# A change to a kernel

A Trainium2 kernel in raw Bass. Each change is traced through the code before it is run; then its result is given, and at the end why.

## The inputs

From the reference program:

~~~python
D_MODEL = 2048
BATCH = 1
SEQ = 256
DEPTH = 2
DEC_BATCH = 8
DEC_SEQ = 1
PAST_LEN = 2048
PAGE_SIZE = 128
N_EVEN = (DEPTH + 1) // 2
N_ODD = DEPTH // 2
N_HEADS = 16
HEAD_DIM = 96
KV_HEADS = 4
HPG = N_HEADS // KV_HEADS
ATT_W = N_HEADS * HEAD_DIM
KVW = 2 * KV_HEADS * HEAD_DIM
CMP_BLOCK = 32
SEL_BLOCK = 64
SEL_RATIO = SEL_BLOCK // CMP_BLOCK
TOP_K = 16
WINDOW = 512
SEL_QBLK = 32
WIN_QBLK = 128
ROPE_THETA = 10000.0
SCALE = HEAD_DIM ** -0.5
FORCE = 1e9
NEG = -1e30
CONV_CH = D_MODEL // 4
CONV_W = 31
POOL_CH = D_MODEL // 4
POOL_WINDOWS = (2, 4, 8, 16)
POOL_GROUPS = len(POOL_WINDOWS)
POOL_GC = POOL_CH // POOL_GROUPS
POOL_STATE = max(POOL_WINDOWS) - 1
SGU_CH = D_MODEL - POOL_CH
SGU_GROUPS = 4
SGU_GC = SGU_CH // SGU_GROUPS
CHUNK = 128
D_FF = 4 * D_MODEL
ALPHA = (2 * DEPTH) ** 0.25
BETA = (8 * DEPTH) ** -0.25
LN_EPS = 1e-5
EVEN_IN = ATT_W + 3 * KVW + 3 * N_HEADS + 2 * CONV_CH
EVEN_CAT = ATT_W + CONV_CH
ODD_IN = POOL_CH + 2 * SGU_CH
~~~

The reference program's inputs, by name, type and shape:

~~~text
x_prompt: float32 [1, 256, 2048]
x_sample: float32 [8, 1, 2048]
cache_cmp_kv: float32 [1, 160, 128, 2, 4, 96]
cache_sel_kv: float32 [1, 160, 128, 2, 4, 96]
cache_win_kv: float32 [1, 8, 512, 2, 4, 96]
state_conv: float32 [1, 8, 30, 512]
state_pool: float32 [1, 8, 15, 512]
page_table: int32 [8, 16]
w_in_even: float32 [1, 2048, 4912]
w_out_even: float32 [1, 2048, 2048]
cmp_pe_k: float32 [1, 32, 96]
cmp_pe_v: float32 [1, 32, 96]
cmp_w_k: float32 [1, 96, 96]
cmp_w_v: float32 [1, 96, 96]
conv_w: float32 [1, 31, 512]
conv_b: float32 [1, 512]
conv_ln_g: float32 [1, 512]
conv_ln_b: float32 [1, 512]
w_in_odd: float32 [1, 2048, 3584]
w_out_odd: float32 [1, 2048, 2048]
pool_w: float32 [1, 4, 128, 128]
pool_scale: float32 [1, 512]
sgu_ln_g: float32 [1, 1536]
sgu_ln_b: float32 [1, 1536]
sgu_w: float32 [1, 4, 128, 128]
sgu_b: float32 [1, 4, 128]
mlp_w1: float32 [2, 2048, 8192]
mlp_w2: float32 [2, 8192, 2048]
ln_mix_g: float32 [2, 2048]
ln_mix_b: float32 [2, 2048]
ln_ffn_g: float32 [2, 2048]
ln_ffn_b: float32 [2, 2048]
~~~

## The kernel

This version passes the check below. Parts that the changes do not touch are left out, as marked.

~~~python
import numpy as np
import concourse.bass as bass
from concourse import mybir
from concourse.alu_op_type import AluOpType as ALU
from contextlib import ExitStack
from collections import namedtuple
from itertools import islice
F32 = mybir.dt.float32
F32R = mybir.dt.float32r
I32 = mybir.dt.int32
ACT = mybir.ActivationFunctionType
AX = mybir.AxisListType
D = 2048
SEQ = 256
NB = 8
NT = SEQ + NB
KT = D // 128
HEADS, HD, KVH = 16, 96, 4
HPG = HEADS // KVH
ATT = HEADS * HD
KVW = 2 * KVH * HD
KW = KVH * HD
PAGES = 16
# ... lines 24 to 32 left out
G_EIN, G_EOUT, G_MLP0, G_OIN, G_OOUT, G_MLP1, G_END = 0, 10, 14, 46, 53, 57, 89
# ... lines 34 to 49 left out
kq0 kq1 kq2 kq3 vq0 vq1 vq2 vq3 vq4 v0 v1 v2 v3 v4 v_used o_half o_row
ln_norm ln_x z_sum z_mean z_cent z_sq z_hi z_edge z_part z_tot z_norm x_fin gb_done ev_done od_done y_init
glu_done conv_sum conv_mean conv_sq conv_var conv_sig conv_y conv_z
pk_prod pk_mm pk_copied pk_mm2 pk_copied2 cv_blk sc_mm sc_read gexp gcexp gp_done q_rot
t_mm t_cp s_mm s_read s_max p_exp pv_mm o_read
cat_src cat_hi cat_tr otok_done relu_done sq_done hh_done hid_ready
# ... lines 56 to 58 left out
def build(nc, io):
    with ExitStack() as ctx:
        base = nc.sbuf_base + (-nc.sbuf_base) % 32
        room = (nc.sbuf_usable_end - base) // 128 * 128 - 128
        ctx.enter_context(nc.sbuf_tensor("whole_buffer", [128, room // 4], F32))
        class Region:
            def __init__(self, start, end):
                self.next, self.end, self.at = start, end, {}
            def __call__(self, name, shape, dt=F32):
# ... lines 68 to 70 left out
                self.at[name] = self.next
                self.next += size + (-size) % 32
                assert self.next <= self.end, (name, "over by", self.next - self.end)
                return nc.alloc_sbuf_tensor_at(name, shape, dt, offset=base + self.at[name])
        new = Region(0, room)
        const = new("const", [128, NCONST])
        param = new("param", [128, NPARAM])
        x = new("x", [128, KT, NT])
        stage = new("stage", [128, 4, NT])
        mean = new("mean", [128, NT])
        rstd = new("rstd", [128, NT])
        wraw = new("wraw", [128, 4, PIECE])
        region_c = new.next
        whi = new("whi", [128, 2, PIECE], F32R)
        wlo = new("wlo", [128, 2, PIECE], F32R)
        region_b = new.next
        xhi = new("xhi", [128, KT, NT + 2], F32R)
        xlo = new("xlo", [128, KT, NT + 2], F32R)
        alph = new("alph", [128, 128])
        gb = new("gb", [128, 4, 2])
        region_a = new.next
        hhi = new("hhi", [128, KT, NT], F32R)
        hlo = new("hlo", [128, KT, NT], F32R)
        yacc = new("yacc", [128, KT, NT])
        sq = new("sq", [128, KT, NT])
        s1 = new("s1", [128, NT])
        s2 = new("s2", [128, NT])
        a_yacc, a_sq = new.at["yacc"], new.at["sq"]
        CHUNKS = ((0, 2), (2, 2), (4, 4), (8, 4), (12, 4))
        a = Region(region_a, room)
        tok = a("tok", [128, 2, ATT + 3 * KVW])
# ... lines 102 to 104 left out
        ptw = a("ptw", [128, 4, 128])
        qtr = a("qtr", [HD, 128])
        psumv = nc.alloc_sbuf_tensor_at("psumv", [128, NB, KW], F32, offset=base + new.at["x"])
        page = a("page", [128, 8, KVW])
        pe_rep = a("pe_rep", [128, 2, HD])
        ptab = a("ptab", [1, NB * PAGES], I32)
        sg = a("sg", [128, 4])
        st = a("st", [128, 48])
        early = Region(a.at["page"], a.at["page"] + 4 * KVW * 4)
        qz = early("qz", [128, NB, 128])
        qzr = early("qzr", [128, NB, 128])
        qzm = nc.alloc_sbuf_tensor_at("qzm", [128, NB, 64], F32, offset=base + new.at["x"] + NB * KW * 4)
        rtmp = early("rtmp", [128, 2, 384])
        pick4 = nc.alloc_sbuf_tensor_at("pick4", [128, 4, 160], F32, offset=base + early.at["qzr"])
        tg = early("tg", [32, 48])
        gt = early("gt", [128, 2, 48])
        pcx = nc.alloc_sbuf_tensor_at("pcx", [128, 128], F32, offset=base + early.at["rtmp"] + 2048)
        unew = nc.alloc_sbuf_tensor_at("unew", [128, 4, NB], F32, offset=base + new.at["mean"])
        swin = nc.alloc_sbuf_tensor_at("swin", [128, 512], F32, offset=base + early.at["rtmp"])
        late = Region(a.at["page"] + 4 * KVW * 4, a.at["page"] + 8 * KVW * 4)
        uext = late("uext", [128, 4, SEQ + CONV_W - 1])
        usx = late("usx", [128, 4, NB, CONV_W])
        rows = late("rows", [128, 6, HD])
        rt = late("rt", [128, NB * CONV_W])
        orow = late("orow", [128, HD])
        small = Region(new.at["rstd"], new.at["rstd"] + 1024)
        pcmp = small("pcmp", [128, NCB])
        imp = small("imp", [128, 32])
        rank = small("rank", [128, 32])
        selm = small("selm", [128, 32])
# ... lines 135 to 154 stand in the diff
        vbuf = nc.alloc_sbuf_tensor_at("vbuf", [128, 5, 4, KW], F32, offset=base + new.at["wraw"])
        c2 = Region(region_c, region_b)
        qpt = c2("qpt", [HD, 2, 8, 128])
# ... lines 158 to 164 stand in the diff
        ocs = hg[0:HD, 4, 0:128]
        psums = nc.alloc_sbuf_tensor_at("psums", [128, KW], F32, offset=base + a.at["hg"] + NT * 4)
        stp = hg[:, 4, 136:264]
        def part(i):
            g, kind, sub = i // 6, i // 3 % 2, i % 3
# ... lines 170 to 175 left out
        pext = o("pext", [128, 4, 15 + SEQ])
# ... lines 177 to 182 left out
        w2s = o("w2s", [128, SEQ + 15])
# ... lines 184 to 195 left out
        w1s = o("w1s", [128, SEQ + 15])
        psa = ctx.enter_context(nc.psum_tensor("psa", [128, 4, 512], F32))
        psm = ctx.enter_context(nc.psum_tensor("psm", [128, 4, 512], F32))
# ... lines 199 to 211 left out
        Q0, KC0, KS0, KWN0 = 0, ATT, ATT + KVW, ATT + 2 * KVW
        def bc(ap, *shape):
            return ap.to_broadcast(list(shape))
        def tiles(G):
            return 3 if isinstance(G, int) and G == G_EOUT - 1 else 4
        block = ctx.enter_context(nc.Block())
        @block.sync
        def _(sp):
# ... lines 220 to 223 left out
            def pages(j, r):
                ids = [sp.value_load(ptab[0:1, bass.ds(j * PAGES + 2 * r + q, 1)], min_val=0, max_val=io.cmp.shape[0] - 1)
# ... lines 226 to 247 left out
            def page_id(r, q):
                return sp.value_load(ptab[0:1, PAGES * r + q:PAGES * r + q + 1], min_val=0, max_val=io.cmp.shape[0] - 1)
            for u in range(40):
                if u < 4:
                    sp.wait_ge(s.lo_ready, 4 * (G_EOUT - 1) + u + 1)
                else:
                    sp.wait_ge(s.k_used, u - 3)
                if u < 8:
                    sp.dma_start(kbuf[:, u % 4, 0:4 * KW], io.wink[u]).then_inc(kin[u % 4], 16)
                    continue
                r, c = u % 8, u // 8 - 1
                for q in range(2):
                    i = page_id(r, 4 * c + q)
                    sp.dma_start(kbuf[:, u % 4, KW * q:KW * q + KW], io.selk[bass.ds(i, 1)].rearrange("a d n -> d (a n)")).then_inc(kin[u % 4], 16)
            for u in range(40):
                if u < 5:
                    sp.wait_ge(s.k_used, (37, 38, 39, 39, 40)[u])
                else:
                    sp.wait_ge(s.v_used, u - 4)
# ... lines 267 to 273 left out
            for p in range(4):
                sp.wait_ge(s.v_used, 37 + p)
# ... lines 276 to 287 left out
        def _(pool):
# ... lines 289 to 293 left out
            pool.wait_ge(s.page_reduced, NB * PAGES)
# ... lines 295 to 304 left out
            pool.wait_ge(s.bank_done, 4 * G_EOUT)
            pool.dma_start(tri[:].rearrange("p a b -> p (a b)"), io.tri).then_inc(s.tri_in, 16)
            for u in range(8, 40):
                if u == 20:
                    pool.wait_ge(s.glu_done, 8)
                    pool.dma_start(io.o_conv_p, uext[:, :, SEQ:SEQ + CONV_W - 1]).then_inc(s.stored, 16)
                    pool.dma_start(io.o_conv_s, usx[:].rearrange("p c b w -> p (c b w)")).then_inc(s.stored, 16)
                pool.wait_ge(s.k_used, u - 3)
                for q in (2, 3):
                    at = PAGES * (u % 8) + 4 * (u // 8 - 1) + q
# ... lines 315 to 317 left out
            for u in range(8, 40):
                pool.wait_ge(s.v_used, u - 4)
                for q in (2, 3):
                    at = PAGES * ((u - 8) // 4) + 4 * (u % 4) + q
# ... lines 322 to 324 left out
            pool.wait_ge(s.x_ready, 32)
            for t in range(2):
                pool.dma_start(io.o_kv_p[t], tok[:, t, ATT:]).then_inc(s.kv_out, 16)
# ... lines 328 to 330 left out
            pool.wait_ge(s.x_ready, 64)
# ... lines 332 to 344 left out
            pool.dma_start(io.o_pool_p, pext[:, :, SEQ:SEQ + 15]).then_inc(s.stored, 16)
# ... lines 346 to 353 left out
        def _(pe):
            mm = nc.tensor.matmul
            def group(G, hi, lo, xbase=None, hooks=None, w=NT):
                nt = tiles(G)
                for p in range(4):
                    pe.wait_ge(s.lo_ready, 4 * G + p + 1)
                    if xbase is not None:
                        pe.wait_ge(xbase[0], min(xbase[1] + 4 * (p + 1), xbase[2]) if len(xbase) > 2 else xbase[1] + 4 * (p + 1))
                    for n in range(nt):
                        if p == 0 and not (isinstance(G, int) and G == 0):
                            pe.wait_ge(s.bank_free, 4 * G - 3 + n)
                        for kk in range(4):
                            k = 4 * p + kk
                            wh = whi[:, p % 2, 512 * kk + 128 * n:512 * kk + 128 * n + 128]
                            wl = wlo[:, p % 2, 512 * kk + 128 * n:512 * kk + 128 * n + 128]
                            out = psa[:, n, 0:w]
                            mm(out, wh, hi[:, k, 0:w], start=(k == 0), stop=False)
                            mm(out, wh, lo[:, k, 0:w], start=False, stop=False)
                            last = mm(out, wl, hi[:, k, 0:w], start=False, stop=(k == KT - 1))
                        if p == 3:
                            last.then_inc(s.bank_done, 1 if n < nt - 1 else 5 - nt)
                        elif n == nt - 1:
                            last.then_inc(s.piece_done, 1)
                        if hooks:
                            hooks(p, n)
# ... lines 379 to 452 left out
            def sample_rows():
# ... lines 454 to 471 left out
                for slot, off in enumerate((KS0, KWN0, KS0 + KW, KWN0 + KW)):
# ... lines 473 to 492 left out
            group(8, xhi, xlo, None, last_hooks)
# ... lines 494 to 518 left out
            group(9, xhi, xlo, None, query_hooks)
            def keys(u):
# ... lines 521 to 526 left out
                if r == 0:
                    if c < 2:
                        pe.wait_ge(s.bank_free, 4 * (G_EOUT - 1) + c + 1)
                    else:
                        pe.wait_ge(s.k_evac, c - 1)
                key = kbuf[:, u % 4, 0:4 * KW].rearrange("p (q t n) -> p q t n", q=4, t=3)
# ... lines 533 to 539 left out
            def values(u):
# ... lines 541 to 550 left out
                if u in (8, 24):
                    pe.wait_ge(s.o_half, phase - 1)
                if u >= 8 and r == 0:
                    pe.wait_ge(s.t_cp, sel_event + c + 1)
                bank = psm[:, 3, :] if phase % 2 == 0 else psa[:, 1, :]
# ... lines 556 to 562 stand in the diff
            key_units, value_units = iter(range(40)), iter(range(40))
            flips = {"n": 0}
            def flip_bank():
                if flips["n"] >= 2:
                    pe.wait_ge(s.t_cp, flips["n"] - 1)
# ... lines 568 to 576 left out
            def plain_queries(g):
                for t in range(2):
                    flip_queries(g, t, tok[:, t, Q0 + g * KW:Q0 + (g + 1) * KW])
            def turned_queries(g):
                pe.wait_ge(s.q_rot, g + 1)
                for t in range(2):
                    flip_queries(g, t, tok[:, t, Q0 + g * KW:Q0 + (g + 1) * KW])
# ... lines 584 to 590 left out
            def block_scores(g):
                pe.wait_ge(s.t_cp, 2 * g + 2)
                if g == 0:
                    pe.wait_ge(s.pk_copied2, 1)
                    pe.wait_ge(s.bank_free, 4 * G_EOUT)
# ... lines 596 to 614 left out
            keys(next(key_units))
            keys(next(key_units))
            pe.wait_ge(s.pk_prod, 1)
            for t in range(2):
                for i in range(8):
                    last = mm(psm[0:HD, 3, i * 8 + 4 * t:i * 8 + 4 * t + 4], cprod[:, t, i * HD:(i + 1) * HD], C("blkz", 28, 32),
                              start=True, stop=True)
            last.then_inc(s.pk_mm, 1)
            keys(next(key_units))
            pe.wait_ge(s.imp_read, 1)
            plain_queries(0)
            keys(next(key_units))
# ... lines 627 to 633 left out
            for g in range(KVH):
                if g:
                    keys(next(key_units))
# ... lines 637 to 639 left out
            keys(next(key_units))
# ... lines 641 to 664 left out
            for g in range(KVH):
                for t in range(2):
                    if g or t:
                        pe.wait_ge(s.o_read, 2 * g + t)
                    mm(psm[:, 2, 0:KW], pct[32 * g:32 * g + 32, t, :], cvblk[32 * g:32 * g + 32, :], start=True, stop=True).then_inc(s.pv_mm, 1)
# ... lines 670 to 689 left out
            def outputs(i, event):
                g, kind, t, h0, nh = part(i)
                pe.wait_ge(s.t_cp, event + 1)
                pe.wait_ge(s.o_read, 8 + i)
                v = (KS0, KWN0)[kind] + KW + g * HD
                for h in range(nh):
                    for a in range(t + 1):
                        n = (t + 1) * h + a
                        last = mm(psm[:, 2, h * HD:(h + 1) * HD], ptp[:, i % 2, 128 * n:128 * n + 128], tok[:, a, v:v + HD],
                                  start=(a == 0), stop=(a == t))
                last.then_inc(s.pv_mm, 1)
            def turn_pair(m, bank, done):
                pe.wait_ge(s.otok_done, done)
                for k in range(2):
                    for t in range(2):
                        c = 128 * (2 * m + k)
                        last = nc.tensor.transpose(bank[:, 256 * k + 128 * t:256 * k + 128 * t + 128], otok[t][:, c:c + 128], ident)
                last.then_inc(s.cat_tr, 1)
            query_event = flips["n"]
            events = {}
            for i in range(26):
                if i < 24:
                    scores(i)
                if i < 4:
                    keys(next(key_units))
                elif i < 24:
                    values(next(value_units))
# ... lines 717 to 740 left out
                if i == 13:
                    pe.wait_ge(s.conv_sum, 1)
                    pe.wait_ge(s.k_evac, 5)
                    for n in range(4):
                        last = mm(psa[:, 0, 0:NT], ones, stage[:, n, :], start=(n == 0), stop=(n == 3))
# ... lines 746 to 751 left out
                if i < 4:
                    keys(next(key_units))
                elif i < 24:
                    values(next(value_units))
                if i == 19:
                    pe.wait_ge(s.o_half, 3)
                    turn_pair(0, psm[:, 3, :], 1)
                if i == 20:
                    pe.wait_ge(s.conv_y, 5)
                    turn_pair(1, psa[:, 0, :], 1)
                if i == 21:
                    pe.wait_ge(s.cat_src, 1)
                    turn_pair(2, psm[:, 3, :], 1)
                if i == 24:
                    pe.wait_ge(s.cat_src, 3)
                    turn_pair(3, psm[:, 3, :], 2)
                if i >= 2:
                    outputs(i - 2, events[i - 2])
            pe.wait_ge(s.o_row, 1)
            pe.wait_ge(s.t_cp, flips["n"])
            for k in range(3):
                for c in range(0, 128, 32):
                    head, d = divmod(128 * k + c, HD)
# ... lines 775 to 784 stand in the diff
                    if p == 0 and n == 3:
                        pe.wait_ge(s.z_sum, L + 1)
                        mm(psm[:, 0, 0:NT], ones, s1[:], start=True, stop=True).then_inc(s.z_mean, 1)
                return hook
            def total_hook(L):
# ... lines 790 to 807 left out
            def mlp(G0, L, xbase, hbase):
                group(G0, xhi, xlo, (s.x_ready, xbase), total_hook(L - 1), WX)
                with pe.Fori(1, 4) as g:
                    group(G0 + g, xhi, xlo, None, None, WX)
                group(G0 + 4, hhi, hlo, (s.hid_ready, hbase))
                with pe.Fori(5, 8) as g:
                    group(G0 + g, hhi, hlo)
                with pe.Fori(1, 3) as f:
                    with pe.Fori(0, 4) as g:
                        group(G0 + f * 8 + g, xhi, xlo, None, None, WX)
                    group(G0 + f * 8 + 4, hhi, hlo, (s.hid_ready, hbase + 16 * f))
                    with pe.Fori(5, 8) as g:
                        group(G0 + f * 8 + g, hhi, hlo)
                with pe.Fori(0, 4) as g:
                    group(G0 + 24 + g, xhi, xlo, None, None, WX)
                group(G0 + 28, hhi, hlo, (s.hid_ready, hbase + 48))
                if L == 1:
                    group(G0 + 29, hhi, hlo)
                    group(G0 + 30, hhi, hlo, None, shift_hook(L))
                    group(G0 + 31, hhi, hlo)
                else:
                    with pe.Fori(5, 7) as g:
# ... lines 830 to 836 stand in the diff
            mlp(G_MLP0, 1, 32, 1)
            group(G_OIN, xhi, xlo, (s.x_ready, 48), total_hook(1), WX)
            group(G_OIN + 1, xhi, xlo, None, None, WX)
            def v_rows(n, half):
                pe.wait_ge(s.od_done, 4 * (2 + n))
                if n and not half:
                    pe.wait_ge(s.vcopied, 2 * n)
                for i in range(2):
                    for t in range(2):
                        last = nc.tensor.transpose(psm[:, half, (2 * i + t) * 128:(2 * i + t + 1) * 128],
                                                   stage[:, 2 * half + i, 128 * t:128 * t + 128], ident)
                if half:
                    for i in range(4):
                        j, c = (4 * n + i) // 3, 128 * ((4 * n + i) % 3)
                        last = mm(psm[32 * j:32 * j + 32, 2, c:c + 128], stage[:, i, NT - 32:NT], ident, start=True, stop=True)
# ... lines 852 to 883 left out
            for n in range(3):
                group(G_OIN + 2 + n, xhi, xlo, None, v_hook(n), WX)
            group(G_OIN + 5, xhi, xlo, None, pool_hook, WX)
            group(G_OIN + 6, xhi, xlo, None, mix_hook, WX)
            group(G_OOUT, xhi, xlo, (s.x_ready, 64))
            group(G_OOUT + 1, xhi, xlo)
            group(G_OOUT + 2, xhi, xlo, None, shift_hook(2))
            group(G_OOUT + 3, xhi, xlo)
            mlp(G_MLP1, 3, 80, 65)
        @block.scalar
        def _(act):
            A = nc.scalar.activation
            def split(G, p):
                act.wait_ge(raw[p], 16 * (G + 1))
                if not (isinstance(G, int) and G == 0 and p < 2):
                    if p == 0:
                        act.wait_ge(s.piece_done, 3 * G)
                    elif p == 1:
                        act.wait_ge(s.bank_done, 4 * G)
                    else:
                        act.wait_ge(s.piece_done, 3 * G + p - 1)
                A(whi[:, p % 2, :], wraw[:, p, :], ACT.Copy).then_inc(s.hi_ready, 1)
# ... lines 906 to 914 left out
            for q in range(4):
                act.wait_ge((s.x_in, s.x1_in, s.x2_in, s.x3_in)[q], 16)
                A(xhi[:, 4 * q:4 * q + 4, 0:NT], x[:, 4 * q:4 * q + 4, :], ACT.Copy).then_inc(s.x_hi, 1)
                if q < 2:
                    split(0, q)
            def page_out(j):
# ... lines 921 to 923 left out
                A(psumv[:, bass.ds(j, 1), :], psm[:, 2, 0:KW].rearrange("p (a n) -> p a n", a=1), ACT.Copy).then_inc(s.act_step, 1)
                A(psums[:], psm[:, 2, 0:KW], ACT.Copy).then_inc(s.pg_evac, 1)
            def stage_group(G, nt=4, out=True):
                for n in range(nt):
# ... lines 928 to 931 left out
                    A(stage[:, n, :], psa[:, n, 0:NT], ACT.Copy).then_inc(s.bank_free, 1)
# ... lines 933 to 938 left out
            def ts_copy(j):
                act.wait_ge(s.ts_ready, j)
                A(tsam[:, bass.ds(j - 1, 1), :], psm[:, 1, 0:128].rearrange("p (a n) -> p a n", a=1), ACT.Copy).then_inc(s.ts_copied, 1)
# ... lines 942 to 969 left out
            def glu_a(n, bank, G):
                act.wait_ge(s.bank_done, 4 * G + bank + 1)
                A(uext[:, n, CONV_W - 1:], psa[:, bank, 0:SEQ], ACT.Copy).then_inc(s.act_step, 1)
                A(unew[:, n, :], psa[:, bank, SEQ:NT], ACT.Copy)\
# ... lines 974 to 981 left out
            A(tg[:], psm[0:32, 0, 96:144], ACT.Copy).then_inc(s.gate_copied, 1)
            A(gt[:].rearrange("p t n -> p (t n)"), psm[:, 0, 0:96], ACT.Copy).then_inc(s.gate_copied, 1)
# ... lines 984 to 986 left out
            A(rows[:, 0, :], psm[:, 2, 0:HD], ACT.Copy).then_inc(s.act_step, 1)
            A(sg[:, 0:3], psm[:, 0, 144:147], ACT.Copy).then_inc(s.act_step, 1)
            A(rows[:, 1:6, :].rearrange("p a d -> p (a d)"), psm[:, 2, 0:480], ACT.Copy).then_inc(s.rows_copied, 1)
# ... lines 990 to 994 left out
            A(qtr[:], psm[0:HD, 0, 256:384], ACT.Copy).then_inc(s.qt_copied, 1)
# ... lines 996 to 1003 left out
            A(bass.AP(pflat.tensor, pflat.offset, [list(pflat.ap[0]), [32, KVH], [132, NB], [1, 4]]),
              psm[:, 2, 0:128].rearrange("p (g a b) -> p g a b", g=KVH, b=4), ACT.Copy).then_inc(s.pc_copied, 1)
            act.wait_ge(s.pk_mm, 1)
            A(sump[:], psm[0:HD, 3, 0:32], ACT.Copy).then_inc(s.act_step, 1)
            for g in range(KVH):
                ins = A(sumr[:, g, :].rearrange("p (a n) -> p a n", n=8),
                        bc(psm[0:HD, 3, 32 + 8 * g:40 + 8 * g].rearrange("p (a n) -> p a n", a=1), HD, HPG, 8), ACT.Copy)
            ins.then_inc(s.pk_copied, 1)
            flips = {"n": 0}
            def flip_copy(dst, parts=128, cols=512):
                n = flips["n"]
                act.wait_ge(s.t_mm, n + 1)
                A(dst, psm[0:parts, n % 2, 0:cols], ACT.Copy).then_inc(s.t_cp, 1)
                flips["n"] += 1
            def queries_copy(g):
                for t in range(2):
                    flip_copy(qpt[:, g % 2, 4 * t:4 * t + 4, :].rearrange("p i n -> p (i n)"), HD)
            def keys_copy(g):
                if g >= 2:
                    act.wait_ge(s.s_mm, 6 * (g - 1))
                flip_copy(ktp[:, g % 2].rearrange("p k n -> p (k n)"), HD)
            queries_copy(0)
            act.wait_ge(s.pk_mm2, 1)
            A(ckp[:], psm[0:HD, 2, 0:32], ACT.Copy).then_inc(s.pk_copied2, 1)
# ... lines 1028 to 1031 left out
            for r in range(NB):
                if r == 0:
                    act.wait_ge(s.ov_mm, 1)
                    A(ovr[:], psm[:, 3, 0:HD], ACT.Copy).then_inc(s.ov_copied, 1)
                if r == 1:
                    act.wait_ge(s.ov_tr, 1)
                    A(ocs, psm[0:HD, 3, 128:256], ACT.Copy).then_inc(s.ov_turned, 1)
                if r == 2:
                    act.wait_ge(s.ocmp_mm, 1)
                    A(ocf[:], psm[:, 3, 256:256 + HD], ACT.Copy).then_inc(s.ocmp_copied, 1)
# ... lines 1042 to 1046 left out
                    A(pc[:].rearrange("p t m n -> p (t m n)"), pc[:].rearrange("p t m n -> p (t m n)"), ACT.Exp)\
                        .then_inc(s.gcexp, 1)
                if r == 4:
                    keys_copy(0)
                if r == 6:
# ... lines 1052 to 1058 stand in the diff
                        act.wait_ge(s.pv_mm, 8 + i - 2)
                    flip_copy(ptp[:, (i - 1) % 2, :])
                if i % 6 == 3 and i < 18:
                    keys_copy(i // 6 + 1)
                if i % 6 == 4 and i < 18:
# ... lines 1064 to 1069 left out
                if i == 2:
                    flip_copy(ptw[:].rearrange("p a n -> p (a n)"))
# ... lines 1072 to 1086 left out
                if i == 5:
                    act.wait_ge(s.sel_ready, 1)
                    for c in range(4):
                        e = 512 * c + 512 + (c == 3)
                        A(srow[:, 512 * c:e], srow[:, 512 * c:e], ACT.Exp, bias=st[:, 28:29], accum_out=st[:, 16 + c:17 + c])\
# ... lines 1092 to 1098 stand in the diff
                        A(hg[:, n, :], stage[:, n, :], ACT.Square).then_inc(s.conv_sq, 1)
                if i == 16:
                    root(1, rstd[:])
                if i in (19, 20, 21):
                    pair_high(i - 19, psa[:, 0, :] if i == 20 else psm[:, 3, :], i - 18)
                if i == 20:
# ... lines 1105 to 1118 stand in the diff
            split(G_EOUT, 1)
            def residual(i, src, scale):
                act.wait_ge(s.x_in, 32)
                A(yacc[:, 4 * i:4 * i + 4, :], src[:, 4 * i:4 * i + 4, :], ACT.Copy, scale=scale).then_inc(s.y_init, 1)
            def first_groups(G0, n, scale):
# ... lines 1124 to 1132 left out
            first_groups(G_EOUT, 8, ALPHA)
            def gain(L, k):
                return Pm("ln", 32 * L + k, 32 * L + k + 1)
            def fold(L):
                G2 = (G_MLP0, G_OIN, G_MLP1)[L] - 2
                G3, Gn = G2 + 1, G2 + 2
                def high(k0):
                    act.wait_ge(s.z_cent, 4 * L + 4)
                    for k in range(k0, k0 + 4):
                        A(xhi[:, k, 0:NT], yacc[:, k, :], ACT.Identity, scale=gain(L, k)).then_inc(s.z_hi, 1)
                later(G2)
                A(xhi[:, :, NT:NT + 2], Pm("ln", 32 * L, 32 * L + 32).rearrange("p (a k) -> p k a", a=2), ACT.Copy).then_inc(s.z_edge, 1)
# ... lines 1145 to 1169 left out
            def whole(L, i, dst, done):
                act.wait_ge(s.z_norm, 4 * L + i + 1)
                for k in range(4 * i, 4 * i + 4):
                    ins = A(dst[:, k, :], yacc[:, k, :], ACT.Identity, scale=alph[:, 32 * L + k:32 * L + k + 1],
                            bias=alph[:, 32 * L + 16 + k:32 * L + 17 + k])
                    if done is s.x_fin:
                        ins.then_inc(done, 1)
                if done is not s.x_fin:
                    ins.then_inc(done, 1)
# ... lines 1179 to 1200 left out
            def hidden(G, g, m, hb, first=None):
                later_with(G, first)
                split(G + 1, 0)
                for n in range(4):
# ... lines 1205 to 1207 left out
                    A(stage[:, n, :], stage[:, n, :], ACT.Relu, bias=gb[:, n, 1:2]).then_inc(s.relu_done, 1)
                    act.wait_ge(s.relu_done, hb + 4 * m + n)
                    A(stage[:, n, :], stage[:, n, :], ACT.Square).then_inc(s.sq_done, 1)
                    act.wait_ge(s.sq_done, hb + 4 * m + n)
                    A(hhi[:, bass.ds(4 * g + n, 1), :], stage[:, n:n + 1, :], ACT.Copy).then_inc(s.hh_done, 1)
# ... lines 1213 to 1243 left out
            for n in range(4):
# ... lines 1245 to 1247 left out
                A(pext[:, n, 15:], stage[:, n, 0:SEQ], ACT.Identity, bias=gb[:, n, 1:2]).then_inc(s.act_step, 1)
                A(psx[:, n, :, 15:16], stage[:, n, SEQ:NT].rearrange("p (b a) -> p b a", a=1), ACT.Identity, bias=gb[:, n, 1:2])\
                    .then_inc(s.od_done, 1)
            def v_copy(n, half):
                act.wait_ge(s.vtr, 2 * n + half + 1)
                A(vtok[:, :, 512 * n + 256 * half:512 * n + 256 * half + 256].rearrange("p t (n c) -> p n t c", n=2),
                  psm[:, half, :].rearrange("p (n t c) -> p n t c", n=2, t=2), ACT.Copy).then_inc(s.vcopied, 1)
            def cat_high(p, src, k0):
# ... lines 1256 to 1260 left out
                A(xhi[:, 4 * p:4 * p + 4, 0:NT], src[:, k0:k0 + 4, :], ACT.Copy).then_inc(s.cat_hi, 4)
            for g in range(1, 7):
# ... lines 1263 to 1279 left out
                if g == 4:
                    A(vsam[:], psm[:, 2, 0:384], ACT.Copy).then_inc(s.vcopied, 1)
# ... lines 1282 to 1288 left out
                for n in range(4):
# ... lines 1290 to 1293 left out
                    A(dst, stage[:, n, :], ACT.Gelu_apprx_tanh, bias=gb[:, n, 1:2]).then_inc(s.od_done, 1)
            cat_high(3, mixb, 8)
            act.wait_ge(s.x_ready, 80)
# ... lines 1297 to 1300 left out
        def _(dve):
# ... lines 1302 to 1312 left out
            def split(G, p):
                dve.wait_ge(s.hi_ready, 4 * G + p + 1)
                V.tensor_tensor(wlo[:, p % 2, :], wraw[:, p, :], whi[:, p % 2, :].bitcast(F32), ALU.subtract).then_inc(s.lo_ready, 1)
# ... lines 1316 to 1332 left out
            for q in range(4):
                dve.wait_ge(s.x_hi, q + 1)
                V.tensor_tensor(xlo[:, 4 * q:4 * q + 4, 0:NT], x[:, 4 * q:4 * q + 4, :], xhi[:, 4 * q:4 * q + 4, 0:NT].bitcast(F32),
                                ALU.subtract).then_inc(s.x_ready, 4)
# ... lines 1337 to 1397 left out
            dve.wait_ge(s.page_reduced, NB * PAGES)
# ... lines 1399 to 1436 left out
            V.tensor_scalar(pcmp[:], pcmp[:], st[:, 0:1], None, ALU.subtract).then_inc(s.cmp_p, 1)
# ... lines 1438 to 1447 left out
            dve.wait_ge(s.bank_done, 4 * G_EOUT)
# ... lines 1449 to 1486 left out
            dve.wait_ge(s.bank_free, 4 * G_EOUT)
            dve.wait_ge(s.conv_in, 16)
            dve.wait_ge(s.padded, 1)
            for n in range(4):
                V.tensor_tensor(uext[:, n, CONV_W - 1:], uext[:, n, CONV_W - 1:], hg[:, n, 0:SEQ], ALU.mult).then_inc(s.glu_done, 1)
                V.tensor_tensor(usx[:, n, :, CONV_W - 1], unew[:, n, :], hg[:, n, SEQ:NT], ALU.mult).then_inc(s.glu_done, 1)
# ... lines 1493 to 1512 left out
            def bank_out(c):
                dve.wait_ge(s.k_used, 8 * c + 8)
                if c == 0:
# ... lines 1516 to 1520 left out
                    V.tensor_scalar(st[:, 3:4], st[:, 2:3], st[:, 9:10], None, ALU.subtract).then_inc(s.win_ready, 1)
# ... lines 1522 to 1568 left out
            for g in range(KVH):
                for t in range(2):
                    o = 2 * g + t
                    dve.wait_ge(s.pv_mm, o + 1)
                    V.tensor_tensor(otok[t][:, g * KW:(g + 1) * KW].rearrange("p (h d) -> p h d", d=HD),
                                    psm[:, 2, 0:KW].rearrange("p (h d) -> p h d", d=HD),
                                    bc(stp[:, 64 + 16 * t + 4 * g:68 + 16 * t + 4 * g].rearrange("p (h a) -> p h a", a=1), 128, HPG, HD),
                                    ALU.mult).then_inc(s.o_read, 1)
# ... lines 1577 to 1597 left out
            def collect(i):
# ... lines 1599 to 1609 left out
                V.tensor_tensor(otmp[:, 0:w].rearrange("p (h d) -> p h d", d=HD), psm[:, 2, 0:w].rearrange("p (h d) -> p h d", d=HD),
                                bc(f.rearrange("p (h a) -> p h a", a=1), 128, nh, HD), ALU.mult).then_inc(s.o_read, 1)
                dve.wait_ge(s.o_read, 8 + i + 1)
                dst = otok[t][:, g * KW + h0 * HD:g * KW + h0 * HD + w]
                ins = V.tensor_tensor(dst, dst, otmp[:, 0:w], ALU.add)
# ... lines 1615 to 1619 left out
            def own_rows(ph):
                dve.wait_ge(s.dve_step, steps["n"])
                dve.wait_ge(s.v_used, (4, 8, 24, 40)[ph])
                src = psm[:, 3, 0:KW] if ph % 2 == 0 else psa[:, 1, 0:KW]
                f = bc(st[:, 32 + 4 * ph:36 + 4 * ph].rearrange("p (r a) -> p r a", a=1), 128, 4, HD)
                V.tensor_tensor(otmp[:].rearrange("p (r d) -> p r d", d=HD), src.rearrange("p (r d) -> p r d", d=HD),
# ... lines 1626 to 1628 left out
                step(V.tensor_reduce(to, otmp[:].rearrange("p (r d) -> p d r", d=HD), AX.X, ALU.add))
# ... lines 1630 to 1633 left out
            def own_factors(n, gate, total, p, lo):
                f = st[:, total:total + 1]
                step(V.reciprocal(f, f))
                step(V.tensor_tensor(f, f, sg[:, gate:gate + 1], ALU.mult))
                V.tensor_tensor(st[:, 11 + n:12 + n], f, p, ALU.mult)
# ... lines 1639 to 1646 stand in the diff
                if i < 24:
                    mask_scores(i)
                if i == 24:
                    dve.wait_ge(s.ocmp_copied, 1)
                    for src, f in ((ocf[:], sg[:, 0:1]), (rows[:, 4, :], st[:, 12:13]), (rows[:, 5, :], st[:, 11:12])):
                        step(V.scalar_tensor_tensor(orow[:], src, f, orow[:], ALU.mult, ALU.add))
                    own_rows(3)
# ... lines 1654 to 1659 stand in the diff
                    bank_out(3)
                if i == 3:
                    dve.wait_ge(s.win_exp, 1)
                    step(V.tensor_tensor(st[:, 5:6], st[:, 5:6], st[:, 6:7], ALU.add))
                    own_factors(0, 2, 5, st[:, 6:7], 32)
# ... lines 1665 to 1672 left out
                if i == 14:
                    dve.wait_ge(s.conv_mean, 1)
                    step(V.tensor_scalar(mean[:], psa[:, 0, 0:NT], 1.0 / 512, None, ALU.mult))
                    for n in range(4):
                        V.tensor_tensor(stage[:, n, :], stage[:, n, :], mean[:], ALU.subtract).then_inc(s.conv_y, 1)
# ... lines 1678 to 1680 left out
                if i in (16, 18, 19, 20):
                    n = (16, 18, 19, 20).index(i)
                    step(V.tensor_tensor(stage[:, n, :], stage[:, n, :], rstd[:], ALU.mult))
                    V.tensor_scalar(stage[:, n, :], stage[:, n, :], Pm("clg", n, n + 1), Pm("clb", n, n + 1), ALU.mult, ALU.add)\
                        .then_inc(s.conv_y, 1)
                if i in (21, 22):
                    for n in (2 * i - 42, 2 * i - 41):
                        dve.wait_ge(s.conv_sig, n + 1)
                        V.tensor_tensor(stage[:, n, :], stage[:, n, :], hg[:, n, :], ALU.mult).then_inc(s.conv_z, 1)
                if i == 17:
                    own_rows(2)
# ... lines 1692 to 1706 stand in the diff
                    dve.wait_ge(s.bank_done, 4 * G + n + 1)
                    y = yacc[:, bass.ds(4 * g + n, 1), :]
                    V.tensor_tensor(y, psa[:, n:n + 1, 0:NT], y, ALU.add).then_inc(s.bank_free, 1)
            def along(v, m):
                return bc(v[:].rearrange("p (a t) -> p a t", a=1), 128, m, NT)
            def group_sum(i, first, done):
# ... lines 1713 to 1719 left out
                if done is None:
                    step(ins)
                else:
                    ins.then_inc(done, 1)
            def fold(G0, L, y):
# ... lines 1725 to 1737 left out
                for i in range(4):
                    v = yacc[:, 4 * i:4 * i + 4, :]
                    V.tensor_tensor(v, v, along(mean, 4), ALU.subtract).then_inc(s.z_cent, 1)
# ... lines 1741 to 1743 left out
                V.tensor_tensor(xlo[:, :, NT:NT + 2], Pm("ln", 32 * L, 32 * L + 32).rearrange("p (a k) -> p k a", a=2),
                                xhi[:, :, NT:NT + 2].bitcast(F32), ALU.subtract)
# ... lines 1746 to 1753 left out
                def low(k0):
                    for k in range(k0, k0 + 4):
                        dve.wait_ge(s.z_hi, KT * L + k + 1)
                        V.scalar_tensor_tensor(xlo[:, k, 0:NT], yacc[:, k, :], Pm("ln", 32 * L + k, 32 * L + k + 1),
                                               xhi[:, k, 0:NT].bitcast(F32), ALU.mult, ALU.subtract).then_inc(s.x_ready, 1)
# ... lines 1759 to 1782 left out
            def spread_root(L, Gn):
# ... lines 1784 to 1787 left out
                step(V.scalar_tensor_tensor(rstd[:], psm[:, 1, 0:NT], 1.0 / D, rstd[:], ALU.mult, ALU.subtract))
                inverse_root(V.tensor_scalar(rstd[:], rstd[:], EPS, None, ALU.add), rstd[:])
                split(Gn, 3)
            def evict(G, n, count):
# ... lines 1792 to 1794 left out
                V.scalar_tensor_tensor(stage[:, n, :], mean[:], gb[:, n, 0:1], psa[:, n, 0:NT], ALU.mult, ALU.add).then_inc(s.bank_free, 1)
                dve.wait_ge(s.bank_free, 4 * G + n + 1)
                V.tensor_tensor(stage[:, n, :], stage[:, n, :], rstd[:], ALU.mult).then_inc(s.ev_done, 1)
# ... lines 1798 to 1801 left out
            def final_groups(G0, y):
# ... lines 1803 to 1814 left out
                def center(i):
                    v = yacc[:, 4 * i:4 * i + 4, :]
                    V.tensor_tensor(v, v, along(mean, 4), ALU.subtract).then_inc(s.z_cent, 1)
# ... lines 1818 to 1867 left out
            def hidden(G, g, m, hb, first=None):
# ... lines 1869 to 1875 left out
                for n in range(4):
                    dve.wait_ge(s.hh_done, hb + 4 * m + n)
                    V.tensor_tensor(hlo[:, bass.ds(4 * g + n, 1), :], stage[:, n:n + 1, :],
                                    hhi[:, bass.ds(4 * g + n, 1), :].bitcast(F32), ALU.subtract).then_inc(s.hid_ready, 1)
# ... lines 1880 to 1960 left out
            def cat_lows(p, src, k0):
                dve.wait_ge(s.cat_hi, 8 + 4 * p + 4)
                V.tensor_tensor(xlo[:, 4 * p:4 * p + 4, 0:NT], src[:, k0:k0 + 4, :], xhi[:, 4 * p:4 * p + 4, 0:NT].bitcast(F32),
                                ALU.subtract).then_inc(s.x_ready, 4)
# ... lines 1965 to 2042 left out
_KV = 3 * KVW
def host_constants():
    c = np.zeros((128, NCONST), np.float32)
    def put(name, a):
        c[:, OFF[name]:OFF[name] + CONST[name]] = np.asarray(a, np.float32).reshape(-1, CONST[name])
    i = np.arange(128)
    put("ident", np.eye(128))
    put("ones", np.ones((128, 128)))
    put("gsum", (i[:, None] // 4 == i[None, :] // 4))
    strip = np.zeros((128, 64), np.float32)
    strip[:, 28:32] = (i[:, None] // 32 == np.arange(4)[None, :]) / 32.0
    put("blkz", strip)
    half = HD // 2
    inv = np.power(np.float32(10000.0), -np.arange(half, dtype=np.float32) / np.float32(half)).astype(np.float32)
    pos = (np.arange(2)[None, :] * 128 + i[:, None]).astype(np.float32)
    ang = (pos[:, :, None] * inv).astype(np.float32)
    put("cosp", np.cos(ang.astype(np.float64)).reshape(128, -1))
    put("sinp", np.sin(ang.astype(np.float64)).reshape(128, -1))
    angs = (np.float32(2048) * inv).astype(np.float64)
    put("coss", np.broadcast_to(np.cos(angs), (128, half)))
    put("sins", np.broadcast_to(np.sin(angs), (128, half)))
    put("causal", np.concatenate([np.zeros((128, 128)), np.where(i[None, :] <= i[:, None], 0.0, -1e30)], 1))
    seen = ((np.arange(8) + 1) * 32 - 1)[None, None, :] <= pos[:, :, None]
    put("cmpadd", np.where(seen, 0.0, -1e30).reshape(128, 16))
    put("cmpmul", seen.reshape(128, 16))
    pick = np.zeros((128, 5, 32), np.float32)
# ... lines 2069 to 2074 left out
    put("strip", (i[:, None] // 32 == np.arange(4)[None, :]))
    put("hsel", (i[:, None] // 8 % 4 == np.arange(4)[None, :]))
    put("rmask", (i[:, None] // 4 % 8 == np.arange(8)[None, :]))
    put("tril", i[:, None] <= i[None, :])
    put("poolr", np.broadcast_to(np.stack([1.0 / np.minimum(2 << g, np.arange(16) + 1) for g in range(4)]).reshape(1, 64), (128, 64)))
    j = np.arange(32)
    tri = np.broadcast_to((j[None, :] < j[:, None]).astype(np.float32).reshape(1, 1024), (128, 1024))
    return c, np.ascontiguousarray(tri)
def kernel(**inputs):
    import concourse.bacc as bacc
    from concourse.bass_utils import run_bass_kernel_spmd as run
    v = {k: np.asarray(a) for k, a in inputs.items()}
    def cols(w):
        n = w.shape[1] // 512
        return w.reshape(4, 4, 128, n, 512).transpose(3, 0, 2, 1, 4).reshape(n, 4, 128, PIECE)
    def feat(a):
        return a.reshape(-1, 128).T
# ... lines 2092 to 2098 stand in the diff
            groups.append(cols(v["mlp_w2"][layer][f * 2048:(f + 1) * 2048]))
        if layer == 0:
            odd = cols(v["w_in_odd"][0])
            groups += [odd[0:1], odd[4:7], odd[1:4], cols(v["w_out_odd"][0])]
    const, tri = host_constants()
    tokens = np.concatenate([v["x_prompt"][0], v["x_sample"][:, 0]], 0)
    par = np.zeros((128, NPARAM), np.float32)
    def put(name, a, rows=128):
        par[0:rows, POFF[name]:POFF[name] + PARAM[name]] = a
    put("ln", np.concatenate([feat(v[n][l]) for l in range(2) for n in ("ln_mix_g", "ln_mix_b", "ln_ffn_g", "ln_ffn_b")], 1))
# ... lines 2109 to 2116 left out
    def spare(a, n):
        a = np.concatenate([a, np.zeros((NB, n, 512), np.float32)], 1)
# ... lines 2119 to 2122 left out
    ins = dict(
        w=np.concatenate(groups, 0),
        x=tokens.T.reshape(KT, 128, NT).transpose(1, 0, 2).reshape(128, KT * NT),
        const=const, tri=tri, param=par,
        pe=np.tile(np.concatenate([v["cmp_pe_k"][0], v["cmp_pe_v"][0]], 1), (4, 1)),
        ptab=v["page_table"].reshape(1, NB * PAGES),
        cmp=v["cache_cmp_kv"][0].reshape(n_pool, 128, KVW),
        selk=sel[:, :, 0].reshape(n_pool, 128, 3, 128).transpose(0, 3, 2, 1).reshape(n_pool, 128, KW),
        selv=sel[:, :, 1].reshape(n_pool, 128, KW),
        wink=win[:, :, 0].reshape(NB, 4, 128, 3, 128).transpose(0, 4, 1, 3, 2).reshape(NB, 128, 4 * KW),
        winv=win[:, :, 1].reshape(NB, 4, 128, KW).transpose(0, 2, 1, 3).reshape(NB, 128, 4 * KW),
        win=win.reshape(NB, 512, KVW),
# ... lines 2135 to 2138 left out
        sguw0=np.broadcast_to(v["sgu_w"][0][:, 0, 0], (128, 4)),
        sgub=v["sgu_b"][0].reshape(512), sgulg=v["sgu_ln_g"][0], sgulb=v["sgu_ln_b"][0],
    )
    ins = {k: np.ascontiguousarray(a) for k, a in ins.items()}
    outs = dict(o_x=(128, KT * NT), o_kv_p=(2, 128, _KV), o_kv_s=(NB, _KV), o_rot=(2, 128, HD), o_win=(NB, 511, KVW),
# ... lines 2144 to 2153 left out
    kv = r["o_kv_p"].reshape(SEQ, 3, 2, KVH, HD)
    kvs = r["o_kv_s"].reshape(NB, 3, 2, KVH, HD)
    rot = r["o_rot"].reshape(2, KVH, NB, HPG, HD)[:, :, :, 0].transpose(0, 2, 1, 3)
    sel_s = np.stack([rot[0], kvs[:, 1, 1]], 1)[:, None]
    win_s = np.concatenate([r["o_win"].reshape(NB, 511, 2, KVH, HD), np.stack([rot[1], kvs[:, 2, 1]], 1)[:, None]], 1)
    def chans(a):
        return np.moveaxis(a, (1, 0), (-2, -1)).reshape(a.shape[2:] + (512,))
    return (y[None, :SEQ], y[SEQ:, None],
# ... lines 2162 to 2167 left out
~~~

## The check

Each version is built for the chip and then run in the instruction-level simulator with its race detector on. The run must end, and the outputs must be finite and agree with the reference within bounds. A version can fail by a data race, a semaphore race, a deadlock, NaN or inf, wrong values, a read of memory that it has not written, or a refusal by the build. The simulator fills memory that was never written with NaN and refuses most reads of bytes that still belong to an earlier tile.

## Change 1, to the kernel above

~~~diff
--- before.py
+++ after.py
@@ -135,20 +135,29 @@
         plift = small("plift", [128, NCB])
         b = Region(region_b, new.at["alph"])
         srow = b("srow", [128, 2112])
-        pts = b("pts", [128, PAGES, 128])
-        cprod = b("cprod", [128, 2, KVW])
         pc = b("pc", [128, 2, 16, 8])
         pct = b("pct", [128, 2, 128])
+        LATE = 10
+        assert b.next <= new.at["xhi"] + LATE * (NT + 2) * 4
+        b.next = new.at["xhi"] + LATE * (NT + 2) * 4
+        pts0 = b("pts0", [128, 12, 128])
+        assert b.next <= new.at["xlo"]
+        b.next = new.at["xlo"]
+        cprod = b("cprod", [128, 2, KVW])
         sumr = b("sumr", [HD, KVH, 32])
         cvblk = b("cvblk", [128, KW])
-        otmp = b("otmp", [128, KW])
         sump = b("sump", [HD, 32])
         ckp = b("ckp", [HD, 32])
         ovr = b("ovr", [128, HD])
+        assert b.next <= new.at["xlo"] + LATE * (NT + 2) * 4
+        b.next = new.at["xlo"] + LATE * (NT + 2) * 4
+        pts1 = b("pts1", [128, 4, 128])
+        otmp = b("otmp", [128, KW])
         ocf = b("ocf", [128, HD])
+        pts = [pts0[:, 0:4], pts0[:, 4:8], pts0[:, 8:12], pts1[:]]
         cmpa = nc.alloc_sbuf_tensor_at("cmpa", [128, 32, 32], F32, offset=base + b.at["srow"])
         cmpb = nc.alloc_sbuf_tensor_at("cmpb", [128, 32, 32], F32, offset=base + b.at["srow"] + 4096)
-        tri = nc.alloc_sbuf_tensor_at("tri", [128, 32, 32], F32, offset=base + b.at["pts"])
+        tri = nc.alloc_sbuf_tensor_at("tri", [128, 32, 32], F32, offset=base + b.at["pts0"])
         qtmp = nc.alloc_sbuf_tensor_at("qtmp", [128, 2, 384], F32, offset=base + b.at["cprod"] + 3072)
         kbuf = nc.alloc_sbuf_tensor_at("kbuf", [128, 4, PIECE], F32, offset=base + new.at["wraw"])
         qsplit = nc.alloc_sbuf_tensor_at("qsplit", [128, KVH, HD], F32, offset=base + early.at["rtmp"] + 1536)
@@ -158,7 +167,8 @@
         otok0 = c2("otok0", [128, ATT])
         pp0 = c2("pp0", [128, 512])
         ktp = c2("ktp", [HD, 2, 2, SEQ])
-        ptp = c2("ptp", [128, 2, 512])
+        c2.next += 4096
+        ptp = a("ptp", [128, 2, 512])
         otok1 = c2("otok1", [128, ATT])
         pp1 = c2("pp1", [128, 512])
         otok, pp = (otok0, otok1), (pp0, pp1)
@@ -556,7 +566,7 @@
                 d = HD * (r % 4)
                 for q in range(4):
                     for g in range(KVH):
-                        p_t = ptw[:, q, 32 * g:32 * g + 32] if u < 8 else pts[:, 4 * c + q, 32 * g:32 * g + 32]
+                        p_t = ptw[:, q, 32 * g:32 * g + 32] if u < 8 else pts[c][:, q, 32 * g:32 * g + 32]
                         last = mm(bank[32 * g:32 * g + 32, d:d + HD], p_t, vbuf[:, u % 5, q, g * HD:(g + 1) * HD],
                                   start=(q == 0 and c == 0), stop=(q == 3 and (u < 8 or c == 3)), skip_group_check=True)
                 last.then_inc(s.v_used, 1)
@@ -775,10 +785,13 @@
                     pick = bass.AP(ident.tensor, ident.offset + head, [list(ident.ap[0]), [32, 4], [4, 8]])
                     last = mm(psm[c:c + 32, 1, 32 * k:32 * k + 32], orow[:, d:d + 32], pick, start=True, stop=True)
             last.then_inc(s.cat_tr, 1)
-            pe.wait_ge(s.o_read, 32)
-            turn_pair(4, psm[:, 2, :], 3)
-            turn_pair(5, psm[:, 0, :], 3)
             pe.wait_ge(s.cat_src, 3)
+            def last_turns(p, n):
+                if (p, n) == (0, 1):
+                    pe.wait_ge(s.o_read, 32)
+                    turn_pair(4, psm[:, 2, :], 3)
+                if (p, n) == (0, 2):
+                    turn_pair(5, psm[:, 0, :], 3)
             WX = NT + 2
             def shift_hook(L):
                 def hook(p, n):
@@ -830,7 +843,7 @@
                         group(G0 + 24 + g, hhi, hlo)
                     group(G0 + 31, hhi, hlo, None, mean_hook)
                     norm()
-            group(G_EOUT, xhi, xlo, (s.x_ready, 16))
+            group(G_EOUT, xhi, xlo, (s.x_ready, 16), last_turns)
             group(G_EOUT + 1, xhi, xlo)
             group(G_EOUT + 2, xhi, xlo, None, shift_hook(0))
             group(G_EOUT + 3, xhi, xlo)
@@ -1052,7 +1065,7 @@
                     flip_copy(pct[:].rearrange("p a n -> p (a n)"), 128, 256)
             def pair_high(m, bank, turned):
                 act.wait_ge(s.cat_tr, turned)
-                A(xhi[:, 2 * m:2 * m + 2, 0:SEQ], bank.rearrange("p (k n) -> p k n", k=2), ACT.Copy).then_inc(s.cat_hi, 1)
+                A(xhi[:, 4 + 2 * m:6 + 2 * m, 0:SEQ], bank.rearrange("p (k n) -> p k n", k=2), ACT.Copy).then_inc(s.cat_hi, 1)
             for i in range(25):
                 if i >= 1:
                     if i >= 3:
@@ -1092,7 +1105,7 @@
                             .then_inc(s.sel_exp, 1)
                 if i == 6:
                     for c in range(4):
-                        flip_copy(pts[:, 4 * c:4 * c + 4, :].rearrange("p a n -> p (a n)"))
+                        flip_copy(pts[c].rearrange("p a n -> p (a n)"))
                 if i == 14:
                     for n in range(4):
                         act.wait_ge(s.conv_y, n + 1)
@@ -1105,14 +1118,15 @@
                     for n in range(4):
                         act.wait_ge(s.conv_y, 4 + n + 1)
                         A(hg[:, n, :], stage[:, n, :], ACT.Sigmoid).then_inc(s.conv_sig, 1)
-            act.wait_ge(s.v_used, 40)
-            act.wait_ge(s.conv_z, 4)
-            A(xhi[:, 12:16, 0:NT], stage[:], ACT.Copy).then_inc(s.cat_hi, 1)
+                if i == 23:
+                    act.wait_ge(s.conv_z, 4)
+                    A(xhi[:, 0:4, 0:NT], stage[:], ACT.Copy).then_inc(s.cat_hi, 1)
             act.wait_ge(s.s_mm, 24)
             split(G_EOUT, 0)
+            act.wait_ge(s.v_used, 40)
             pair_high(3, psm[:, 3, :], 4)
             act.wait_ge(s.cat_tr, 5)
-            A(xhi[:, 0:12, SEQ:NT].rearrange("p (g k) n -> p k g n", k=3),
+            A(xhi[:, 4:16, SEQ:NT].rearrange("p (g k) n -> p k g n", k=3),
               psm[:, 1, 0:96].rearrange("p (k g n) -> p k g n", k=3, g=4), ACT.Copy).then_inc(s.cat_hi, 1)
             pair_high(4, psm[:, 2, :], 6)
             pair_high(5, psm[:, 0, :], 7)
@@ -1639,8 +1653,8 @@
                 step(V.tensor_scalar(st[:, lo:lo + 8], C("rmask"), f, None, ALU.mult))
             def pair_low(m, bank, high, done, n):
                 dve.wait_ge(s.cat_hi, high)
-                V.tensor_tensor(xlo[:, 2 * m:2 * m + 2, 0:SEQ], bank.rearrange("p (k n) -> p k n", k=2),
-                                xhi[:, 2 * m:2 * m + 2, 0:SEQ].bitcast(F32), ALU.subtract).then_inc(done, n)
+                V.tensor_tensor(xlo[:, 4 + 2 * m:6 + 2 * m, 0:SEQ], bank.rearrange("p (k n) -> p k n", k=2),
+                                xhi[:, 4 + 2 * m:6 + 2 * m, 0:SEQ].bitcast(F32), ALU.subtract).then_inc(done, n)
             for i in range(26):
                 if i == 4:
                     bank_out(4)
@@ -1654,6 +1668,10 @@
                     dve.wait_ge(s.o_row, 1)
                 if i >= 2:
                     collect(i - 2)
+                if i == 24:
+                    split(G_EOUT, 0)
+                    dve.wait_ge(s.cat_hi, 4)
+                    V.tensor_tensor(xlo[:, 0:4, 0:NT], stage[:], xhi[:, 0:4, 0:NT].bitcast(F32), ALU.subtract).then_inc(s.x_ready, 4)
                 if i < 4:
                     taps(5)
                 if i == 1:
@@ -1692,15 +1710,13 @@
                 if i in (20, 21, 22):
                     pair_low(i - 20, psa[:, 0, :] if i == 21 else psm[:, 3, :], i - 19, s.cat_src, 1)
             dve.wait_ge(s.otok_done, 3)
-            split(G_EOUT, 0)
             dve.wait_ge(s.cat_hi, 6)
-            V.tensor_tensor(xlo[:, 0:12, SEQ:NT].rearrange("p (g k) n -> p k g n", k=3),
+            V.tensor_tensor(xlo[:, 4:16, SEQ:NT].rearrange("p (g k) n -> p k g n", k=3),
                             psm[:, 1, 0:96].rearrange("p (k g n) -> p k g n", k=3, g=4),
-                            xhi[:, 0:12, SEQ:NT].rearrange("p (g k) n -> p k g n", k=3).bitcast(F32), ALU.subtract).then_inc(s.x_ready, 4)
+                            xhi[:, 4:16, SEQ:NT].rearrange("p (g k) n -> p k g n", k=3).bitcast(F32), ALU.subtract).then_inc(s.x_ready, 4)
             pair_low(3, psm[:, 3, :], 5, s.x_ready, 4)
             pair_low(4, psm[:, 2, :], 7, s.x_ready, 2)
             pair_low(5, psm[:, 0, :], 8, s.x_ready, 2)
-            V.tensor_tensor(xlo[:, 12:16, 0:NT], stage[:], xhi[:, 12:16, 0:NT].bitcast(F32), ALU.subtract).then_inc(s.x_ready, 4)
             split(G_EOUT, 1)
             def add_group(G, g):
                 for n in range(4):
@@ -2092,7 +2108,8 @@
     we = v["w_in_even"][0]
     cut = ATT + _KV
     we = np.concatenate([we[:, :cut + 48], np.zeros((D, 80), np.float32), we[:, cut + 48:], np.zeros((D, 128), np.float32)], 1)
-    groups = [cols(we), cols(v["w_out_even"][0])]
+    wo = v["w_out_even"][0]
+    groups = [cols(we), cols(np.concatenate([wo[ATT:], wo[:ATT]], 0))]
     for layer in range(2):
         for f in range(4):
             groups.append(cols(v["mlp_w1"][layer][:, f * 2048:(f + 1) * 2048]))
~~~

### Trace

1. Hunks, in order.
   - Layout of `b`: `pc` and `pct` follow `srow`. `pts` splits into `pts0` (xhi k≥10) and `pts1` (xlo k≥10). `cprod`, `sumr`, `cvblk`, `sump`, `ckp`, `ovr` go under xlo k<10; `otmp` and `ocf` follow `pts1`; `tri` is based on `pts0`.
   - `ptp` moves from `c2` to `a`, leaving a 4096-byte hole.
   - `values` reads `pts[c][:, q]`.
   - PE: turns 4 and 5 move into the hook `last_turns` of group G_EOUT.
   - ACT: `pair_high` is shifted by 4 k; the `pts` copies are renamed; the conv high moves to xhi[0:4] at i==23; the v_used 40 wait moves after split 0; sample columns go to 4:16.
   - DVE: `pair_low` is shifted; split 0 and the conv low move to i==24; sample columns go to 4:16; the old conv low is removed.
   - Host: rows of `w_out_even` are rotated, conv rows first.

2. Layout in bytes. One k of xhi is 266*4 = 1064, and xhi is 17024. `srow` is 0..8448, `pc` ..9472, `pct` ..10496, and LATE starts at 10640, so the first assert holds. `pts0` is 12*512 = 6144, ending at 16784 ≤ 17024. In xlo: cprod 6144, sumr 6656, cvblk 8192, sump 8320, ckp 8448, ovr 8832 ≤ 10640. Then pts1 10640..12688, otmp ..14224, ocf ..14608, below 17024. `tri` needs 4096 of pts0's 6144, and `qtmp` is cprod+3072..6144. All asserts hold.

3. Do the high writes hit live bytes? Conv high covers xhi 0..4256 and pair 0 covers 4256..6384, both in `srow`. Its last printed use is the exp at i==5 and the turn copied by `flip_copy(pts[c]...)` at i==6; the writes come at 19 and 23. Pair 1 (6384..8512) reaches 64 bytes into `pc`; pair 2 (8512..10640) covers `pc` and `pct`. `pct` is read by the eight pv matmuls before the part loop, and `cat_tr` from later PE work orders ACT behind them. Pair 3 begins at 10640, on `pts0`; `act.wait_ge(s.v_used, 40)` stands before it. Sample columns come after that wait too. Closed.

4. Low writes: conv low covers xlo 0..4256 (cprod, read for `pk_mm`). Pairs 0 to 2 cover 4256..10640 (cprod, sumr, cvblk, sump, ckp, ovr), all finished before the part loop. Pair 3 low reaches pts1 and the start of otmp; pair 4 reaches otmp; pair 5 reaches ocf. The sample columns touch otmp earliest, after `dve.wait_ge(s.otok_done, 3)`, which follows the last `collect`. `own_rows(3)` is followed by the o_row wait. ocf is read at i==24. No live reader remains.

5. Why may split 0 run sooner? `c2`: qpt 0..8192, otok0 ..14336, pp0 ..16384, ktp ..20480, hole ..24576, otok1 ..30720, pp1 ..32768. whi half 0 is qpt; wlo half 0 is ktp plus the hole. ACT waits s_mm 24 before whi half 0, and DVE's write follows through hi_ready 41. The old ptp would still be feeding outputs(23) here, but it now lies elsewhere.

6. Is wraw piece 0 loaded in time? SP waits `v_used` 37; bytes 0..8192 cover vbuf slots 0 and 1, last used by units 35 and 36. That fits 37.

7. Deadlock around i==24. ACT i=23 waits conv_z 4, made by DVE i=22; DVE 22 needs conv_sig from ACT i=20 and cat_hi 3 from ACT i=21. ACT i=24 waits pv_mm 30, reached by outputs(21) in PE i=23. DVE i=24 first runs own_rows(3), needing v_used 40: values run twice per part for i=4..23, 40 units. collect(22) needs PE i=24 with turn 3, which needs cat_src 3 (DVE 22) and otok_done 2 (earlier groups). DVE then waits hi_ready 41: ACT leaves its loop needing PE's turn of part 23, s_mm 24 and raw, none of which waits on DVE's later work. cat_hi 4 is three pairs plus conv, already issued. No cycle.

8. Counts of `cat_hi`: pairs 1,2,3; conv 4; pair 3 is 5; sample 6; pair 4 is 7; pair 5 is 8. The DVE waits 4, 6, 5, 7, 8 match. `cat_tr`: turns 0..3 give 4, own row 5, turn 4 is 6, turn 5 is 7; ACT's waits match.

9. `x_ready` from 16: conv 20, sample 24, pair 3 28, pairs 4 and 5 32. Group p=0 reads k0..3 at 20. p=1 reads k4..7 at 24, pairs 0 and 1 being covered by cat_src 3. p=2 reads k8..11 at 28. p=3 reads k12..15 at 32. Each operand is covered.

10. Could the hook deadlock? p=0 n=0,1 run, then o_read 32 (8 + 24 parts, from DVE i=25), which needs only PE outputs(23), already issued. Turns 4 and 5 occur within p=0, while ACT's split 1 waits on them; PE needs lo_ready 42 only at p=1. otok is still intact then. No cycle.

11. PSUM banks of the early group. psa 0: turn 1 was read by pair_low(1), covered by cat_src 3. psa 1: own_rows(3) read it, covered by o_row 1. psa 2 and 3 are written only after o_read 32. The bank selection inside `scores` is left out, but printed uses (conv on psa 0, values on psa 1) agree with scores on 2 and 3. Turn 4 into psm 2 follows o_read 32; turn 5 into psm 0 follows the t_cp flips wait. The Trainium skill's page on PSUM says clears stay within one bank and its quadrants, so transposes in psm leave the open psa groups' bits alone.

12. Moved `ptp`: ACT writes it by flip_copy before PE reads it. It sits at the end of `a`; yacc initialisation follows cat_tr 7, after all outputs. Space: the prefix before `a` is 122816 bytes plus const and param. `a` has 59360 printed bytes plus hg's 5280, plus 4096 now, plus left-out allocations. The MLP layout takes 69696 from the same start, so the growth is plausible, but the total cannot be formed.

13. Host: 512 conv rows first, then 1536 attention rows, giving k0..3 and k4..15; it matches 4+2m and `4:16` with g,k order unchanged. `pts[c][:, q]` equals the old 4c+q.

14. Weighing: no fault found. The riskiest access is the early group writing psa 2 and 3 after part scores, closed by `pe.wait_ge(s.o_read, 32)` at (0,1). Remaining doubt lies in the room of region `a` and the hidden score banks. The forecast is a pass.

Verdict before the run: it passes the check (chance of passing: 82 in 100).

### Result

The version was refused by the build.

~~~text
AssertionError: SBUF tensor pts0_103 offset=123728 not aligned to 32
  line 2168, in kernel: build(nc, io)
  line 143, in build: pts0 = b("pts0", [128, 12, 128])
  line 74, in __call__: return nc.alloc_sbuf_tensor_at(name, shape, dt, offset=base + self.at[name])
~~~

## Trying a fix

The first line of the message refuses `pts0` because offset 123728 is not a multiple of 32: 123728 = 3866*32 + 16. Allocations through `Region.__call__` stay aligned while `self.next` starts aligned, since it pads each size. Change 1 sets the cursor by hand: `b.next = new.at["xhi"] + LATE * (NT + 2) * 4`. `base` and the start of `xhi` are aligned, but 10*266*4 = 10640 = 332*32 + 16. The same line for `xlo` makes the same slip, as `xlo` lies 17024 = 532*32 bytes further on; `pts1` would be refused next. A repair must round both cursors up, not down, because k=9, which pair 2 writes early, ends at 10640. Rounding at these two places leaves the k order and every wait as they are.

~~~diff
--- before.py
+++ after.py
@@ -141,4 +141,5 @@
         assert b.next <= new.at["xhi"] + LATE * (NT + 2) * 4
         b.next = new.at["xhi"] + LATE * (NT + 2) * 4
+        b.next += (-b.next) % 32
         pts0 = b("pts0", [128, 12, 128])
         assert b.next <= new.at["xlo"]
@@ -152,4 +153,5 @@
         assert b.next <= new.at["xlo"] + LATE * (NT + 2) * 4
         b.next = new.at["xlo"] + LATE * (NT + 2) * 4
+        b.next += (-b.next) % 32
         pts1 = b("pts1", [128, 4, 128])
         otmp = b("otmp", [128, KW])
~~~

Both cursors move to 10656 = 333*32. `pts0` then ends at 16800, within 17024, and `pts1`, `otmp` and `ocf` end at 14624, below the end of `b`. The early writes stop at 10640, so none reaches the moved tiles, and the later ones keep their waits. The build stopped before `ptp` was placed, so the room of region `a` is still untested, as are the early split and the hidden score banks. A pass is likely. Chance of passing: 80 in 100.

The patched version passed the check.

The build now takes the placement, region `a` has room for `ptp`, and the version passes, though the patched version was not run on a chip. The patch cures the fault: both cursors now start on a multiple of 32. It adds no wait and gives up no part of the change, only 16 bytes at each cursor. The second rounding, before `pts1`, was not tested alone. The other cursors that the change sets by hand, `b.next = new.at["xlo"]` and `c2.next += 4096`, already stand on multiples of 32.

The reason given for rounding up and not down was too strong. `pair_high` and `pair_low` write only the columns `0:SEQ`, so pair 2 stops at 9*1064 + 1024 = 10600, below 10624, the next multiple of 32 down. The sample columns of k=9 lie above 10600 and are written only after `act.wait_ge(s.v_used, 40)`. Rounding up keeps the tiles clear of the whole of k=9, but the early write of pair 2 does not force it.

## Why change 1 failed

The deciding rule, a 32-byte start for an allocated SBUF tensor, comes from the message; the rounding of `base` and of sizes hints at it. The Trainium skill's page on SBUF gives element alignment for operands, a different rule. In the passing kernel each tensor in `b` began at the region's aligned start or followed a predecessor of padded size, so no raw offset entered the cursor.

On a chip. The build refuses this version, so no program exists and nothing reaches a chip.

The trace in hindsight. Step 2 is where the trace went wrong. It worked out "LATE starts at 10640", checked only that neighbours fit, and closed with "All asserts hold". The allocator's own demand on a start was never tested. The assumption was that a hand-set cursor is as good as one advanced by the region. The printed `base = nc.sbuf_base + (-nc.sbuf_base) % 32` shows the multiple that the code keeps to, and dividing by it was the missing step.

Step 12 also miscounts: 122816 bytes is the sum up to the end of `xlo`, without `alph` (512) and `gb` (32), so region `a` starts at 123360 plus `const` and `param`. Step 4 misplaces one overlap: by step 2's offsets, pair 4 covers xlo 12768..14896 and so reaches both `otmp` and `ocf` (14224..14608), while pair 5 starts at 14896, past `ocf`. Step 3 overstates another: pair 1 writes columns `0:SEQ` only, so it stops at 7*1064 + 1024 = 8472 and reaches 24 bytes into `pc`, not 64. None of these slips bears on the result.

Step 14 placed the remaining doubt in the room of region `a` and the score banks, neither of which the message names. The failing build did not reach the ordering steps; the patched version did, and passed with the waits and counts as the change left them.

To carry over. When a change sets or moves an allocator's cursor by hand, reduce the resulting offset modulo the alignment the allocator keeps (32 here), and check whether rounding is applied to starts or only to sizes.
